# A change to a kernel

A Trainium2 kernel in raw Bass. Each change is traced through the code before it is run; then its result is given, and at the end why.

## The inputs

From the reference program:

~~~python
D_MODEL = 1024
BATCH = 1
SEQ = 1024
DEPTH = 2
GRID_W = 64
CTX_LEN = 256
N_EVEN = (DEPTH + 1) // 2
N_ODD = DEPTH // 2
MOD_CHUNKS = 6
EPS = 1e-6
CHUNK = 128
GMLP_GROUP_W = 128
D_GMLP = D_MODEL // 2
GMLP_GROUPS = D_GMLP // GMLP_GROUP_W
FOURIER_GROUP_W = 128
D_FOURIER = D_MODEL // 2
FOURIER_GROUPS = D_FOURIER // FOURIER_GROUP_W
EVEN_IN = 2 * D_GMLP + D_FOURIER
EVEN_MIX = D_GMLP + D_FOURIER
HEAD_DIM = 64
N_HEADS = (D_MODEL // 2) // HEAD_DIM
N_KV_HEADS = 2
Q_PER_KV = N_HEADS // N_KV_HEADS
WINDOW = 128
ATT_BLOCK = 128
AXIS_DIM = HEAD_DIM // 2
ROPE_BASE = 10000.0
D_CONV = D_MODEL // 2
CONV_WIDTH = 3
Q_W = N_HEADS * HEAD_DIM
KV_W = N_KV_HEADS * HEAD_DIM
ODD_SPLITS = (Q_W, Q_W + KV_W, Q_W + 2 * KV_W, Q_W + 2 * KV_W + D_CONV, Q_W + 2 * KV_W + 2 * D_CONV)
ODD_IN = Q_W + 2 * KV_W + 3 * D_CONV
ODD_MIX = Q_W + D_CONV
N_EXPERTS = 64
TOP_K = 6
D_EXPERT = 256
D_SHARED = 256
ROUTED_SCALE = 2.5
EXPERT_BLOCK = 128
_drawn_inputs = setup_inputs
def setup_inputs(seed: int = 0) -> dict:
    key = jax.random.key(seed)
    k = jax.random.split(key, 26)
    d = D_MODEL
    def nrm(kk, shape, scale):
        return jax.random.normal(kk, shape, jnp.float32) * scale
    return {
        "x": nrm(k[0], (BATCH, SEQ, d), 1.0),
        "c": nrm(k[1], (BATCH, d), 1.0),
        "ctx": nrm(k[2], (BATCH, CTX_LEN, d), 1.0),
        "c_ctx": nrm(k[3], (d,), 1.0),
        "ada_w": nrm(k[4], (DEPTH, d, MOD_CHUNKS * d), 0.01),
        "ada_b": nrm(k[5], (DEPTH, MOD_CHUNKS * d), 0.02),
        "norm1_g": 1.0 + nrm(k[6], (DEPTH, d), 0.02),
        "norm2_g": 1.0 + nrm(k[7], (DEPTH, d), 0.02),
        "ev_w_in": nrm(k[8], (N_EVEN, d, EVEN_IN), d ** -0.5),
        "ev_w_s": nrm(k[9], (N_EVEN, GMLP_GROUPS, CHUNK, CHUNK), CHUNK ** -0.5),
        "ev_b_s": 1.0 + nrm(k[10], (N_EVEN, GMLP_GROUPS, CHUNK), 0.02),
        "ev_w_out": nrm(k[11], (N_EVEN, EVEN_MIX, d), EVEN_MIX ** -0.5),
        "od_w_in": nrm(k[12], (N_ODD, d, ODD_IN), d ** -0.5),
        "od_q_norm_g": 1.0 + nrm(k[13], (N_ODD, HEAD_DIM), 0.02),
        "od_k_norm_g": 1.0 + nrm(k[14], (N_ODD, HEAD_DIM), 0.02),
        "od_sink": nrm(k[15], (N_ODD, N_HEADS), 0.5),
        "od_conv_w": nrm(k[16], (N_ODD, CONV_WIDTH, D_CONV), CONV_WIDTH ** -0.5),
        "od_w_out": nrm(k[17], (N_ODD, ODD_MIX, d), ODD_MIX ** -0.5),
        "router_w": nrm(k[18], (DEPTH, d, N_EXPERTS), d ** -0.5),
        "router_b": nrm(k[19], (DEPTH, N_EXPERTS), 0.01),
        "exp_w_gate": nrm(k[20], (DEPTH, N_EXPERTS, d, D_EXPERT), d ** -0.5),
        "exp_w_up": nrm(k[21], (DEPTH, N_EXPERTS, d, D_EXPERT), d ** -0.5),
        "exp_w_down": nrm(k[22], (DEPTH, N_EXPERTS, D_EXPERT, d), D_EXPERT ** -0.5),
        "sh_w_gate": nrm(k[23], (DEPTH, d, D_SHARED), d ** -0.5),
        "sh_w_up": nrm(k[24], (DEPTH, d, D_SHARED), d ** -0.5),
        "sh_w_down": nrm(k[25], (DEPTH, D_SHARED, d), D_SHARED ** -0.5),
    }
def setup_inputs(seed=0):
    import zlib
    import numpy as np
    out = dict(_drawn_inputs(seed))
    spreads = {}
    factors = {'ctx': 4.28,
     'c_ctx': 2.861,
     'norm1_g': 3.633,
     'ev_b_s': 5.468,
     'od_q_norm_g': 49.982,
     'od_k_norm_g': 48.606,
     'od_sink': 8.0,
     'norm2_g': 3.302}
    for name, (base, spread) in spreads.items():
        noise = np.random.default_rng([zlib.crc32(name.encode()), seed]).standard_normal(out[name].shape)
        drawn = base * np.exp(spread * noise) if base else spread * noise
        out[name] = __import__('jax').numpy.asarray(drawn.astype(out[name].dtype))
    for name, factor in factors.items():
        out[name] = (out[name] * factor).astype(out[name].dtype)
    return out
~~~

## The kernel

This version passes the check below. Parts that the changes do not touch are left out, as marked.

~~~python
from contextlib import ExitStack
import numpy as np
import concourse.bass as bass
from concourse import mybir
F32, BF16, I32, U32 = mybir.dt.float32, mybir.dt.bfloat16, mybir.dt.int32, mybir.dt.uint32
ALU = mybir.AluOpType
ACT = mybir.ActivationFunctionType
AX = mybir.AxisListType
ds = bass.ds
P = 128
D = 1024
KT = D // P
SEQ, CTX = 1024, 256
LT, CT = SEQ // P, CTX // P
NT = LT + CT
TOK = SEQ + CTX
# ... lines 17 to 19 left out
HEADS, KVH, DH = 8, 2, 64
QW, KVW = HEADS * DH, KVH * DH
ODD_IN = QW + 2 * KVW + 3 * HALF
ROPE = DH // 4
NE, TOPK, DE = 64, 6, 256
SCALE_ROUTED = 2.5
MOD = 6 * D
BANK = 512
# ... lines 28 to 36 left out
RING = 4
W_COLS = 20480
class Machine:
    def __init__(self, nc, ctx, io):
        self.nc, self.ctx, self.io, self.sems = nc, ctx, io, {}
        def sb(name, shape, dt=F32):
            return ctx.enter_context(nc.sbuf_tensor(name, shape, dt))
        self.ht = sb("ht", [P, KT * TOK])
        self.arena = sb("arena", [P, W_COLS + KT * TOK])
        self.w = self.arena[:, 0:W_COLS]
        self.mx = self.arena[:, W_COLS:W_COLS + KT * TOK]
        self.bc = sb("bc", [P, 4 * D])
        self.gt = sb("gt", [P, 2 * D])
        self.st = sb("st", [P, 2 * D])
        self.kv = sb("kv", [P, NT * 2 * KVW])
        self.ident = sb("ident", [P, P])
        self.ones = sb("ones", [P, P], BF16)
        self.before = sb("before", [P, P], BF16)
# ... lines 55 to 61 stand in the diff
        self.slots = sb("slots", [P, TABLE, 2], I32)
        self.index = self.kv[:, NT * NE:NT * NE + 4].bitcast(I32)
        self.regs = self.kv[0:1, 1024:1024 + 3 * P].bitcast(I32)
        self.ps = ctx.enter_context(nc.psum_tensor("ps", [P, 8 * BANK], F32))
        def dram(name, shape, dt=F32):
            return nc.dram_tensor(name, shape, dt).ap()
        self.modrow = dram("modrow", [2, 2, MOD])
        self.xres = dram("xres", [TOK, D])
        self.h2 = dram("h2", [TOK + P, D])
# ... lines 71 to 73 left out
        self.stage_done = self.sem("stage_done")
    def sem(self, name):
        if name not in self.sems:
            self.sems[name] = self.ctx.enter_context(self.nc.semaphore(name))
        return self.sems[name]
    def bank(self, n, cols=BANK):
        return self.ps[:, n * BANK:n * BANK + cols]
# ... lines 81 to 83 left out
def wait_some(eng, sem, value):
    if not (isinstance(value, int) and value == 0):
        eng.wait_ge(sem, value)
def settle(eng, sem):
    eng.sem_inc(sem)
def bcast(row, parts=P):
    return row.partition_broadcast(parts)
def along(ap, axis, shape):
    return ap.unsqueeze(axis).broadcast_to(shape)
class Stage:
    def __init__(self, m):
        self.m, self.nc = m, m.nc
        self.mine = []
    def signals(self, stage, names):
        return [self.own(f"{stage}_{name}") for name in names.split()]
    def own(self, name):
        self.mine.append(self.m.sem(name))
        return self.mine[-1]
    def sync(self, sp):
        pass
    def pool(self, pool):
        pass
# ... lines 106 to 111 left out
class Setup(Stage):
    def __init__(self, m):
        super().__init__(m)
        self.made, self.loaded, self.stored = self.signals("setup", "made loaded stored")
    def sync(self, sp):
        m, io = self.m, self.m.io
        sp.dma_start(m.st[:, 0:KT], io["c"].rearrange("o (p k) -> (o p) k", k=KT)).then_inc(self.loaded, 16)
        sp.dma_start(m.st[:, KT:2 * KT], io["c_ctx"].rearrange("(p k) -> p k", k=KT)).then_inc(self.loaded, 16)
        sp.wait_ge(self.made, 1)
        sp.dma_start(m.h2[DUMMY:DUMMY + P, :], m.bc[:, 0:D]).then_inc(self.stored, 16)
        sp.dma_start(m.y[DUMMY:DUMMY + P, :], m.bc[:, 0:D]).then_inc(self.stored, 16)
        sp.wait_ge(self.stored, 32)
# ... lines 124 to 135 stand in the diff
        g.memset(m.band[:, :], 0.0)
        g.iota(m.iota_e[:, :], [[1, NE]], base=0, channel_multiplier=0, allow_small_or_imprecise_dtypes=True)
        g.iota(m.iota_blk[:, :], [[0, 1]], base=0, channel_multiplier=P, allow_small_or_imprecise_dtypes=True)
        pool.drain()
        g.affine_select(out=m.ident[:, :], in_=m.ident[:, :], compare_op=ALU.not_equal, fill=1.0, base=0,
                        pattern=[[-1, P]], channel_multiplier=1)
        g.affine_select(out=m.before[:, :], in_=m.before[:, :], compare_op=ALU.is_gt, fill=0.0, base=0,
                        pattern=[[1, P]], channel_multiplier=-1)
        g.affine_select(out=m.band[:, 0:P], in_=m.band[:, 0:P], compare_op=ALU.is_ge, fill=MASKED, base=0,
                        pattern=[[1, P]], channel_multiplier=-1)
# ... lines 146 to 204 stand in the diff
        self.wl = self.own(f"in_w")
        if layer == 0:
            self.win, self.cols, self.tiles = EVEN_IN, [(HALF, HALF)], range(NT)
        else:
            self.win, self.cols, self.tiles = ODD_IN, [(0, QW), (QW, 2 * KVW)], range(NT)
    def weights(self):
        return self.m.w[:, 0:KT * self.win].rearrange("p (k n) -> p k n", k=KT)
    def parts(self, t):
        return self.cols if self.layer == 0 or t < LT else self.cols[1:]
# ... lines 214 to 223 left out
    def sync(self, sp):
        m, io, L = self.m, self.m.io, self.layer
        win = io["ev_w_in" if L == 0 else "od_w_in"][0].rearrange("(p k) n -> p k n", k=KT)
        for i, (row, seg) in enumerate(((0, 1), (0, 0), (1, 1), (1, 0))):
            sp.dma_start(m.bc[:, i * D:(i + 1) * D],
                         bcast(m.modrow[L, row, seg * D:(seg + 1) * D])).then_inc(self.mods, 16)
# ... lines 230 to 261 left out
    def act(self, act):
        m, a = self.m, self.nc.scalar
        for t in range(NT + 2):
# ... lines 265 to 278 left out
            if t >= 2:
                u = t - 2
                act.wait_ge(self.rows, u + 1)
                for i in range(2 - len(self.parts(u)), 2):
                    part = self.cols[i] if len(self.cols) == 2 else self.cols[0]
# ... lines 284 to 320 left out
        m, te = self.m, self.nc.tensor
# ... lines 322 to 345 left out
        last = te.transpose(m.ps[:, bank * BANK + k * P:bank * BANK + (k + 1) * P], by_slab[:, k, :], m.ident[:, :])
    return last
TOKEN_CHUNKS = [(0, 512), (512, 512), (1024, 256)]
class EvenProjections(Stage):
    def __init__(self, m):
        super().__init__(m)
        self.ws, self.wst, self.wst_sb, self.gelu_v, self.stats = self.signals("ev", "ws wst wst_sb gelu_v stats")
        self.std, self.vn, self.product, self.done, self.spatial = self.signals("ev", "std vn product done spatial")
        self.gated, self.bias = self.signals("ev", "gated bias")
    def sync(self, sp):
        m, io = self.m, self.m.io
# ... lines 357 to 368 left out
        m, te = self.m, self.nc.tensor
# ... lines 370 to 394 left out
        for q, (_, slab, c0, n) in enumerate(self.chunks()):
# ... lines 396 to 405 left out
    def dve(self, dve):
# ... lines 407 to 422 left out
        for i in range(G):
            part = self.v_rows()[:, i * P:(i + 1) * P]
# ... lines 425 to 428 left out
        bias = m.st[:, 0:512].rearrange("p (g n) -> p g n", g=4)
# ... lines 430 to 436 left out
class Fourier(Stage):
    H = SEQ // 2
    def __init__(self, m):
        super().__init__(m)
        self.tables, self.channel, self.spread_a, self.spread_d, self.cosine = self.signals("fft", "tables channel spread_a spread_d cosine")
        self.sine, self.sin_sb, self.folded, self.ctx_sum, self.ctx_out = self.signals("fft", "sine sin_sb folded ctx_sum ctx_out")
    def sync(self, sp):
        m, io = self.m, self.m.io
# ... lines 445 to 452 left out
        m, te = self.m, self.nc.tensor
# ... lines 454 to 491 left out
    def act(self, act):
        m, a = self.m, self.nc.scalar
        for t in range(NT):
            act.wait_ge(self.channel, t + 1)
            a.copy(self.spectrum(t)[:, 0:512], m.bank(2 * (t % 2))).then_inc(self.spread_a, 1)
        for g in range(4):
# ... lines 498 to 500 left out
            a.copy(m.st[:, (g % 2) * 512:(g % 2 + 1) * 512], m.bank(3 * (g % 2) + 1)).then_inc(self.sin_sb, 1)
        for g in range(4):
            act.wait_ge(self.ctx_sum, g + 1)
            a.copy(m.mx[:, (4 + g) * TOK + SEQ:(5 + g) * TOK], m.bank(6 + g % 2, CTX)).then_inc(self.ctx_out, 1)
    def dve(self, dve):
        m, v, H = self.m, self.nc.vector, self.H
        for t in range(NT):
            dve.wait_ge(self.channel, t + 1)
            v.tensor_copy(self.spectrum(t)[:, 512:1024], m.bank(2 * (t % 2) + 1)).then_inc(self.spread_d, 1)
        for g in range(4):
            out = m.mx[:, (4 + g) * TOK:(4 + g) * TOK + SEQ]
            cosines, sines = m.bank(3 * (g % 2)), m.st[:, (g % 2) * 512:(g % 2 + 1) * 512]
            dve.wait_ge(self.cosine, g + 1)
            dve.wait_ge(self.sin_sb, g + 1)
# ... lines 515 to 534 stand in the diff
        return self.m.w[:, self.W_Y + (t % 2) * D:self.W_Y + (t % 2 + 1) * D]
    def x(self, t):
        return self.m.st[:, (t % 2) * D:(t % 2 + 1) * D]
    def load_weights(self, sp):
        m, io, L = self.m, self.m.io, self.layer
        wout = io["ev_w_out" if L == 0 else "od_w_out"][0].rearrange("(k p) n -> p k n", p=P)
        sp.dma_start(m.w[:, 0:KT * D].rearrange("p (k n) -> p k n", k=KT), wout).then_inc(self.wl, 16)
        sp.dma_start(m.w[:, self.W_ROUTER:self.W_HROW].rearrange("p (k n) -> p k n", k=KT),
                     io["router_w"][L].rearrange("(p k) n -> p k n", k=KT)).then_inc(self.wl, 16)
    def sync(self, sp):
        m, io, L = self.m, self.m.io, self.layer
        self.load_weights(sp)
        for i, (row, seg) in enumerate(((0, 4), (0, 3), (1, 4), (1, 3))):
            sp.dma_start(m.bc[:, i * D:(i + 1) * D],
                         bcast(m.modrow[L, row, seg * D:(seg + 1) * D])).then_inc(self.mods, 16)
        for row in range(2):
            sp.dma_start(m.gt[:, row * D:(row + 1) * D],
                         bcast(m.modrow[L, row, 2 * D:3 * D])).then_inc(self.mods, 16)
        n = self.tiles
        for t in range(n + 1):
            if t < n:
                tok = slice(t * P, (t + 1) * P)
                if t >= 2:
                    sp.wait_ge(self.hready, t - 1)
                    sp.wait_ge(self.xs[t % 2], 16 * (t // 2))
# ... lines 560 to 563 left out
                sp.dma_start(self.x(t), src).then_inc(self.xl[t % 2], 16)
            if t >= 1:
                u = t - 1
                tok = slice(u * P, (u + 1) * P)
                sp.wait_ge(self.x_new, u + 1)
                sp.dma_start(m.xres[tok, :], self.x(u)).then_inc(self.xs[u % 2], 16)
                sp.wait_ge(self.hready, u + 1)
                sp.dma_start(m.h2[tok, :], self.hrow(u)).then_inc(self.hs[u % 2], 16)
        for i in range(2):
            sp.wait_ge(self.xs[i], 8 * n)
            sp.wait_ge(self.hs[i], 8 * n)
    def act(self, act):
        m, a = self.m, self.nc.scalar
        n = self.tiles
        for t in range(n + 2):
            if t < n:
                act.wait_ge(self.x_new, t + 1)
                act.drain()
                a.activation(m.w[:, self.W_JUNK:self.W_JUNK + D], self.x(t), ACT.Square,
                             accum_out=m.ss[:, t:t + 1]).then_inc(self.squared, 1)
                act.wait_ge(self.varied, t + 1)
                a.activation(m.rstd[:, t:t + 1], m.rstd[:, t:t + 1], ACT.Sqrt).then_inc(self.rooted, 1)
            if 1 <= t <= n:
                u = t - 1
                act.wait_ge(self.transposed, u + 1)
                a.copy(self.ht_part(u, 0), m.bank(4).rearrange("p (k n) -> p k n", k=4)).then_inc(self.hta, 1)
# ... lines 590 to 596 stand in the diff
    def dve(self, dve):
        m, v = self.m, self.nc.vector
# ... lines 599 to 604 stand in the diff
                b = 2 * (t % 2) * BANK
                v.tensor_tensor(self.ytmp(t), m.ps[:, b:b + D], m.gt[:, c * D:(c + 1) * D], ALU.mult).then_inc(self.gated_y, 1)
                dve.wait_ge(self.xl[t % 2], 16 * (t // 2 + 1))
                dve.drain()
                v.tensor_tensor(self.x(t), self.x(t), self.ytmp(t), ALU.add).then_inc(self.x_new, 1)
                dve.wait_ge(self.squared, t + 1)
                v.tensor_scalar(m.rstd[:, t:t + 1], m.ss[:, t:t + 1], 1.0 / D, EPS, ALU.mult, ALU.add).then_inc(self.varied, 1)
                dve.wait_ge(self.rooted, t + 1)
# ... lines 613 to 620 left out
                v.tensor_tensor(self.hrow(t), self.hrow(t), m.bc[:, (2 * c + 1) * D:(2 * c + 2) * D],
                                ALU.add).then_inc(self.hready, 1)
            if t >= 1:
                u = t - 1
                dve.wait_ge(self.transposed, u + 1)
                v.tensor_copy(self.ht_part(u, 1), m.bank(5).rearrange("p (k n) -> p k n", k=4)).then_inc(self.htd, 1)
    def pe(self, pe):
        m, te = self.m, self.nc.tensor
        n = self.tiles
        pe.wait_ge(self.wl, 32)
        wout = m.w[:, 0:KT * D].rearrange("p (k n) -> p k n", k=KT)
        router = m.w[:, self.W_ROUTER:self.W_HROW].rearrange("p (k n) -> p k n", k=KT)
        for t in range(n + 2):
            if t < n:
                if t >= 2:
                    pe.wait_ge(self.gated_y, t - 1)
                for h in range(2):
                    for k in range(KT):
# ... lines 639 to 652 stand in the diff
                u = t - 1
                pe.wait_ge(self.hready, u + 1)
                if u >= 1:
                    pe.wait_ge(self.hta, u)
                    pe.wait_ge(self.htd, u)
                transpose_rows(te, m, self.hrow(u), 4).then_inc(self.transposed, 1)
class OddProjections(Stage):
    ROPE_AT = KT * ODD_IN
    GAIN_AT = ROPE_AT + 2 * LT * 2 * ROPE
    STD_AT = GAIN_AT + 2 * DH
    NSTD = LT * HEADS + NT * KVH
    CONV_AT = STD_AT + NSTD
    QTMP_AT = 20480 - 2 * QW
# ... lines 666 to 672 stand in the diff
        sp.dma_start(m.w[:, self.ROPE_AT:self.ROPE_AT + 2 * n], io["rope"]).then_inc(self.tables, 16)
        sp.dma_start(m.w[:, self.GAIN_AT:self.GAIN_AT + DH], bcast(io["od_q_norm_g"][0])).then_inc(self.tables, 16)
        sp.dma_start(m.w[:, self.GAIN_AT + DH:self.GAIN_AT + 2 * DH], bcast(io["od_k_norm_g"][0])).then_inc(self.tables, 16)
# ... lines 676 to 688 left out
        m, te = self.m, self.nc.tensor
        w = m.w[:, 0:KT * ODD_IN].rearrange("p (k n) -> p k n", k=KT)
        users = (self.gin_out, self.z_out, self.out_done)
        for n, (_, _, col, half) in enumerate(self.products()):
# ... lines 693 to 712 left out
    def dve(self, dve):
# ... lines 714 to 738 left out
        gain = m.w[:, self.GAIN_AT:self.GAIN_AT + 2 * DH]
# ... lines 740 to 773 left out
        for half in range(2):
# ... lines 775 to 787 left out
        for half in range(2):
# ... lines 789 to 793 left out
class Attention(Stage):
# ... lines 795 to 803 left out
    def __init__(self, m):
        super().__init__(m)
        self.sink, self.padded, self.kt_made, self.keys_sb, self.q_row = self.signals("att", "sink padded kt_made keys_sb q_row")
        self.q_t, self.q_sb, self.scored, self.unloaded, self.maxed = self.signals("att", "q_t q_sb scored unloaded maxed")
        self.exped, self.turned, self.pt_sb, self.product, self.o_sb = self.signals("att", "exped turned pt_sb product o_sb")
        self.o_t, self.o_out, self.pe_settled = self.signals("att", "o_t o_out pe_settled")
# ... lines 810 to 826 left out
    def tiles(self, eng, body):
# ... lines 828 to 833 left out
        m, io = self.m, self.m.io
        sp.dma_start(self.negated_sink(), bcast(io["od_sink"][0])).then_inc(self.sink, 16)
    def pool(self, pool):
        m, g = self.m, self.nc.gpsimd
        for h in range(KVH):
            g.memset(m.ht[0:DH, h * self.KCOLS:h * self.KCOLS + P], 0.0)
            g.memset(m.ht[0:DH, h * self.KCOLS + (LT + 1) * P:h * self.KCOLS + (LT + 2) * P], 0.0)
        vr = self.v_rows().rearrange("p (t c) -> p t c", c=KVW)
        g.memset(vr[:, 0, :], 0.0)
        g.memset(vr[:, LT + 1, :], 0.0)
        kv = m.kv[:, :].rearrange("p (t c) -> p t c", t=NT)
        g.tensor_copy(vr[:, 1:LT + 1, :], kv[:, 0:LT, KVW:])
        g.tensor_copy(vr[:, LT + 2:, :], kv[:, LT:, KVW:])
        masks = m.w[:, self.MASK_AT:self.SMALL_AT].rearrange("p (i c) -> p i c", i=3)
        for i in range(3):
            g.tensor_copy(masks[:, i, :], m.band[:, :])
        pool.drain()
        g.memset(masks[:, 0, 0:P], MASKED)
        g.memset(masks[:, 2, 2 * P:], MASKED)
        pool.drain()
        g.memset(m.gt[:, 1024:1025], 0.0).then_inc(self.padded, 1)
        for t in range(2):
            g.tensor_copy(m.gt[:, t * QW:(t + 1) * QW], m.bc[:, t * QW:(t + 1) * QW]).then_inc(self.q_row, 1)
        with pool.Fori(0, (LT - 2) // 2) as u:
            for half in range(2):
                t = 2 * u + (2 + half)
                pool.wait_ge(self.q_t, 4 * u + 2 * (half + 1))
                g.tensor_copy(m.gt[:, half * QW:(half + 1) * QW], m.bc[:, ds(t * QW, QW)]).then_inc(self.q_row, 1)
    def transpose_q(self, pe, t, tp, half):
        m, te = self.m, self.nc.tensor
# ... lines 864 to 871 left out
        m, te = self.m, self.nc.tensor
# ... lines 873 to 880 left out
        m, te = self.m, self.nc.tensor
# ... lines 882 to 892 left out
        m, te = self.m, self.nc.tensor
# ... lines 894 to 898 left out
        m, te = self.m, self.nc.tensor
# ... lines 900 to 904 left out
        for half in range(2):
# ... lines 906 to 1031 left out
class Route(Stage):
# ... lines 1033 to 1036 left out
    SIG, SEL, OH, PR, MASKF, MASKB = 0, 640, 1280, 5120, 8960, 9600
    SCATTER_FROM = 4
    def __init__(self, m, layer, tiles, experts):
        super().__init__(m)
        self.shared_w, self.bias, self.gate_up, self.silu_done, self.h_made = self.signals("route", "shared_w bias gate_up silu_done h_made")
        self.h_t, self.ht_sb, self.down, self.y_sb, self.sig = self.signals("route", "h_t ht_sb down y_sb sig")
        self.mask, self.ranked, self.default_made, self.default_stored, self.placed = self.signals("route", "mask ranked default_made default_stored placed")
        self.table, self.expert_out, self.regs_in = self.signals("route", "table expert_out regs_in")
        self.ys = [self.own(f"route_y{i}") for i in range(2)]
        self.scattered = m.sem(f"route_scattered_{layer}")
        self.layer, self.n, self.experts = layer, tiles, experts
    def gt(self, at, n):
        return self.m.gt[:, at:at + n]
    def sync(self, sp):
        m, io, L, n = self.m, self.m.io, self.layer, self.n
        for part in expert_parts(m, 2 * SLOT, io["sh_w_gate"][L], io["sh_w_up"][L], io["sh_w_down"][L]):
# ... lines 1053 to 1075 left out
    def pool(self, pool):
        m, g, n = self.m, self.nc.gpsimd, self.n
        g.iota(m.slots[:, :, 0], [[1, TABLE]], base=0, channel_multiplier=TABLE)
        ent = self.gt(self.ENT, n * TOPK * 2).bitcast(I32).rearrange("p (i c) -> p i c", c=2)
        g.iota(ent[:, :, 0].rearrange("p (t k) -> p t k", k=TOPK), [[P, n], [0, TOPK]], base=0, channel_multiplier=1)
        g.memset(self.gt(self.ONES, NE), 1.0).then_inc(self.default_made, 1)
        start, done = self.SCATTER_FROM, 0
        for t in range(n):
            pool.wait_ge(self.silu_done, 2 * t + 2)
            if t:
                pool.wait_ge(self.h_t, t)
            g.tensor_tensor(m.st[:, D + 512:D + 768], m.st[:, D:D + 256], m.st[:, D + 256:D + 512],
                            ALU.mult).then_inc(self.h_made, 1)
            if t < start:
                continue
            if t == start:
                pool.wait_ge(self.placed, 1)
                pool.wait_ge(self.default_stored, 16)
            upto = n * TOPK * (t - start + 1) // (n - start)
            for i in range(done, upto):
                g.indirect_dma_start(out=m.slot_table, out_offset=bass.IndirectOffsetOnAxis(
                    ap=self.gt(self.DK + i, 1).bitcast(I32), axis=0), in_=ent[:, i, :], in_offset=None).then_inc(self.scattered, 16)
            done = upto
# ... lines 1099 to 1101 left out
        m, te, n = self.m, self.nc.tensor, self.n
# ... lines 1103 to 1123 left out
        m, te, n = self.m, self.nc.tensor, self.n
# ... lines 1125 to 1154 left out
    def dve(self, dve):
        m, v, n = self.m, self.nc.vector, self.n
        N = n * TOPK
        mx = lambda at, k: m.mx[:, at:at + k]
# ... lines 1159 to 1177 left out
        product = mx(self.PR, N * NE).rearrange("p (i e) -> p i e", e=NE)
# ... lines 1179 to 1236 left out
    both = w.rearrange("p (h k n) -> p k h n", h=2, k=KT)
    for k in range(KT):
        last = te.matmul(bank.rearrange("p (h n) -> p h n", h=2), tile(k), both[:, k], start=(k == 0), stop=(k == KT - 1))
# ... lines 1240 to 1242 left out
def down_product(te, m, h_t, w, bank):
    down = w.rearrange("p (k n) -> p k n", k=2)
    for half in range(2):
        for k in range(2):
            last = te.matmul(m.bank(bank + half), h_t[:, k * P:(k + 1) * P], down[:, k, half * BANK:(half + 1) * BANK],
# ... lines 1248 to 1255 stand in the diff
        self.layer, self.nblk = layer, blocks_bound(tiles * P)
        self.wl = [self.own(f"moe_w{i}") for i in range(RING)]
        self.xl = [m.sem(f"moe_rows{i}_{layer}") for i in range(2)]
        self.added = m.sem(f"moe_added_{layer}")
    def load(self, sp, e, slot):
        io, L = self.m.io, self.layer
        for dst, src in expert_parts(self.m, slot * SLOT, *(
                io[f"exp_w_{s}"][L, ds(e, 1)].rearrange("o r n -> (o r) n") for s in ("gate", "up", "down"))):
            sp.dma_start(dst, src).then_inc(self.wl[slot], 16)
    def used(self, eng):
        return eng.value_load(self.m.regs[0:1, 2 * P:2 * P + 1], min_val=1, max_val=self.nblk)
    def blocks(self, eng, body):
        used = self.used(eng)
        body(0, 0, True)
        with eng.Fori(0, self.nblk // 2) as i:
            for half in range(2):
                b = 2 * i + (1 + half)
                with eng.If(b < used):
                    body(b, 1 - half, False)
        return eng.value_load(self.m.regs[0:1, 2 * P + 1:2 * P + 2], min_val=0, max_val=self.nblk - 1)
    def sync(self, sp):
# ... lines 1277 to 1282 stand in the diff
                first = sp.value_load(m.regs[0:1, ds(P + e - (RING - 1), 1)], min_val=0, max_val=self.nblk)
                sp.wait_ge(self.down, first + 1)
                self.load(sp, e, slot)
        for slot in range(RING):
            sp.wait_ge(self.wl[slot], 48 * NE // RING + 1)
    def rows(self, parity):
        return self.m.bc[:, parity * D:(parity + 1) * D]
    def rows_t(self, parity):
        return self.m.bc[:, (2 + parity) * D:(3 + parity) * D]
    def pool(self, pool):
# ... lines 1293 to 1298 left out
        def fetch(b, parity, taken):
            take_index(b, parity, taken)
            g.indirect_dma_start(out=self.rows(parity), out_offset=None, in_=m.h2, in_offset=bass.IndirectOffsetOnAxis(
                ap=m.index[:, parity:parity + 1], axis=0)).then_inc(self.xl[parity], 16)
        def scatter(b, i):
# ... lines 1304 to 1307 left out
            g.indirect_dma_start(out=m.y, out_offset=bass.IndirectOffsetOnAxis(ap=m.index[:, i:i + 1], axis=0),
                                 in_=m.st[:, 0:D], in_offset=None, compute_op=ALU.add).then_inc(self.added, 16)
# ... lines 1310 to 1319 left out
        final = self.blocks(pool, body)
# ... lines 1321 to 1332 left out
    def pe(self, pe):
        m, te = self.m, self.nc.tensor
# ... lines 1335 to 1363 left out
        final = self.blocks(pe, body)
        turn_h(final)
        down(final, expert(final))
    def gate(self, b):
        return self.m.slots[:, ds(b, 1), 1:2].rearrange("p b c -> p (b c)").bitcast(F32)
    def act(self, act):
# ... lines 1370 to 1391 left out
        final = self.blocks(act, body)
        h_out(final)
        y_out(final)
    def dve(self, dve):
# ... lines 1396 to 1399 left out
        def y_out(b):
            dve.wait_ge(self.down, b + 2)
            wait_some(dve, self.added, 16 * b)
            v.tensor_scalar(m.st[:, 512:1024], m.bank(5), self.gate(b), None, ALU.mult).then_inc(self.y_d, 1)
        half_d(0, 0)
        def body(b, parity, first):
            dve.wait_ge(self.silu_done, b + 1)
            wait_some(dve, self.h_t, b)
            v.tensor_tensor(m.st[:, D + 256:D + 512], m.st[:, D:D + 256], m.bank(0)[:, 256:512], ALU.mult).then_inc(self.h_made, 1)
            half_d(b + 1, 1 - parity)
            if not first:
# ... lines 1411 to 1457 stand in the diff
            for n, stage in enumerate(stages):
                stage.sync(sp)
                m.meet(sp, 2 * n + 1)
# ... lines 1461 to 1511 left out
def kernel(**inputs):
# ... lines 1513 to 1517 left out
    io = {name: nc.dram_tensor(name, a.shape, mybir.dt.from_np(a.dtype), kind="ExternalInput").ap()
          for name, a in arrays.items()}
    io["out"] = nc.dram_tensor("out", (1, SEQ, D), F32, kind="ExternalOutput").ap()
    build(nc, io)
    return run_bass_kernel_spmd(nc, [arrays], core_ids=[0]).results[0]["out"]
~~~

## The check

Each version is built for the chip and then run in the instruction-level simulator with its race detector on. The run must end, and the outputs must be finite and agree with the reference within bounds. A version can fail by a data race, a semaphore race, a deadlock, NaN or inf, wrong values, a read of memory that it has not written, or a refusal by the build. The simulator fills memory that was never written with NaN and refuses most reads of bytes that still belong to an earlier tile.

## Change 1, to the kernel above

~~~diff
--- before.py
+++ after.py
@@ -55,7 +55,7 @@
         self.iota_e = sb("iota_e", [P, NE])
         self.iota_blk = sb("iota_blk", [P, 1])
         self.band = sb("band", [P, 3 * P])
-        self.cond = sb("cond", [P, KT, 2])
+        self.cond = sb("cond", [P, KT, 32])
         self.ss = sb("ss", [P, NT])
         self.rstd = sb("rstd", [P, NT])
         self.logits = self.kv[:, 0:NT * NE].rearrange("p (t e) -> p t e", e=NE)
@@ -124,12 +124,14 @@
     def act(self, act):
         m = self.m
         act.wait_ge(self.loaded, 32)
-        self.nc.scalar.activation(m.cond[:, :, :].rearrange("p k c -> p c k"),
+        act.wait_ge(self.made, 2)
+        self.nc.scalar.activation(m.cond[:, :, 0:2].rearrange("p k c -> p c k"),
                                   m.st[:, 0:2 * KT].rearrange("p (c k) -> p c k", c=2), ACT.Silu)
     def pool(self, pool):
         m, nc = self.m, self.nc
         g = nc.gpsimd
         g.memset(m.bc[:, 0:D], 0.0).then_inc(self.made, 1)
+        g.memset(m.cond[:, :, :], 0.0).then_inc(self.made, 1)
         g.memset(m.ident[:, :], 0.0)
         g.memset(m.ones[:, :], 1.0)
         g.memset(m.before[:, :], 1.0)
@@ -146,59 +148,66 @@
         g.affine_select(out=m.band[:, 2 * P:], in_=m.band[:, 2 * P:], compare_op=ALU.is_ge, fill=MASKED, base=0,
                         pattern=[[-1, P]], channel_multiplier=1)
 class Modulation(Stage):
-    CHUNKS = MOD // BANK
-    RING = 5
+    SLAB = MOD
+    RING = 3
+    GROUPS = 4
+    COLS = MOD // GROUPS
     def __init__(self, m, layer):
         super().__init__(m)
-        self.product, self.evacuated, self.ready, self.rows, self.stored = self.signals("mod", "product evacuated ready rows stored")
+        self.product, self.rows, self.ready, self.stored = self.signals("mod", "product rows ready stored")
         self.layer = layer
-        self.chunk = [self.own(f"mod_chunk{i}") for i in range(self.RING)]
-    def wchunk(self, j):
-        s = (j % self.RING) * KT * BANK
-        return self.m.w[:, s:s + KT * BANK].rearrange("p (k n) -> p k n", k=KT)
+        self.slab = [self.own(f"mod_slab{i}") for i in range(self.RING)]
+    def wslab(self, k):
+        s = (k % self.RING) * self.SLAB
+        return self.m.w[:, s:s + self.SLAB]
     def sync(self, sp):
         m, io, L = self.m, self.m.io, self.layer
         w = io["ada_w"][L].rearrange("(p k) n -> p k n", k=KT)
-        for j in range(self.CHUNKS):
-            if j >= self.RING:
-                sp.wait_ge(self.product, j - self.RING + 1)
-            sp.dma_start(self.wchunk(j), w[:, :, j * BANK:(j + 1) * BANK]).then_inc(self.chunk[j % self.RING], 16)
-            if j == 0:
-                sp.dma_start(m.mx[0:2, 0:MOD], bcast(io["ada_b"][L], 2)).then_inc(self.rows, 16)
-                sp.dma_start(m.mx[0:2, MOD:MOD + D], bcast(io["norm1_g"][L], 2)).then_inc(self.rows, 16)
-                sp.dma_start(m.mx[0:2, MOD + D:MOD + 2 * D], bcast(io["norm2_g"][L], 2)).then_inc(self.rows, 16)
+        for k in range(KT):
+            if k >= self.RING:
+                sp.wait_ge(self.product, k - self.RING + 1)
+            sp.dma_start(self.wslab(k), w[:, k, :]).then_inc(self.slab[k % self.RING], 16)
+            if k == 0:
+                for g in range(self.GROUPS):
+                    part = slice(32 * g, 32 * g + 32)
+                    sp.dma_start(m.mx[part, 0:self.COLS],
+                                 bcast(io["ada_b"][L, g * self.COLS:(g + 1) * self.COLS], 32)).then_inc(self.rows, 16)
+                    gain = io["norm1_g" if g < 2 else "norm2_g"][L, (g % 2) * BANK:(g % 2 + 1) * BANK]
+                    sp.dma_start(m.mx[part, self.COLS:self.COLS + BANK], bcast(gain, 32)).then_inc(self.rows, 16)
         sp.wait_ge(self.ready, 1)
-        sp.dma_start(m.modrow[L], m.ht[0:2, 0:MOD]).then_inc(self.stored, 16)
-        sp.wait_ge(self.stored, 16)
+        for g in range(self.GROUPS):
+            sp.dma_start(m.modrow[L, :, g * self.COLS:(g + 1) * self.COLS],
+                         m.ht[32 * g:32 * g + 2, 0:self.COLS]).then_inc(self.stored, 16)
+        sp.wait_ge(self.stored, 64)
     def pe(self, pe):
-        m = self.m
-        for j in range(self.CHUNKS):
-            pe.wait_ge(self.chunk[j % self.RING], 16 * (j // self.RING + 1))
-            if j >= 4:
-                pe.wait_ge(self.evacuated, j - 3)
-            for k in range(KT):
-                last = self.nc.tensor.matmul(m.bank(j % 4)[0:2, :], m.cond[:, k, :], self.wchunk(j)[:, k, :],
-                                             start=(k == 0), stop=(k == KT - 1))
+        m, te = self.m, self.nc.tensor
+        for k in range(KT):
+            pe.wait_ge(self.slab[k % self.RING], 16 * (k // self.RING + 1))
+            for q in range(self.COLS // BANK):
+                for g in range(self.GROUPS):
+                    c = g * self.COLS + q * BANK
+                    last = te.matmul(m.ps[32 * g:32 * g + 32, q * BANK:(q + 1) * BANK], m.cond[:, k, :],
+                                     self.wslab(k)[:, c:c + BANK], start=(k == 0), stop=(k == KT - 1))
             last.then_inc(self.product, 1)
     def dve(self, dve):
         m, v = self.m, self.nc.vector
-        row = m.ht[0:2, 0:MOD]
-        dve.wait_ge(self.rows, 48)
-        for j in range(self.CHUNKS):
-            c = slice(j * BANK, (j + 1) * BANK)
-            dve.wait_ge(self.product, j + 1)
-            v.tensor_tensor(row[:, c], m.bank(j % 4)[0:2, :], m.mx[0:2, c], ALU.add).then_inc(self.evacuated, 1)
-        dve.drain()
-        for i, g in ((1, 0), (4, 1)):
-            part = row[:, i * D:(i + 1) * D]
-            last = v.scalar_tensor_tensor(part, part, 1.0, m.mx[0:2, MOD + g * D:MOD + (g + 1) * D], ALU.add, ALU.mult)
+        row = m.ht[:, 0:self.COLS]
+        dve.wait_ge(self.rows, 16 * 2 * self.GROUPS)
+        dve.wait_ge(self.product, KT)
+        v.tensor_tensor(row, m.ps[:, 0:self.COLS], m.mx[:, 0:self.COLS], ALU.add)
+        dve.drain()
+        for g in range(self.GROUPS):
+            c = slice(2 * BANK, 3 * BANK) if g % 2 == 0 else slice(0, BANK)
+            part = row[32 * g:32 * g + 32, c]
+            last = v.scalar_tensor_tensor(part, part, 1.0, m.mx[32 * g:32 * g + 32, self.COLS:self.COLS + BANK],
+                                          ALU.add, ALU.mult)
         last.then_inc(self.ready, 1)
 class NormIn(Stage):
     def __init__(self, m, layer):
         super().__init__(m)
-        self.mods, self.xfree, self.squared, self.varied, self.rooted = self.signals("in", "mods xfree squared varied rooted")
-        self.hready, self.transposed, self.hta, self.htd, self.rows = self.signals("in", "hready transposed hta htd rows")
-        self.rows_out, self.x_new = self.signals("in", "rows_out x_new")
+        self.mods, self.x_new, self.squared, self.varied, self.rooted = self.signals("norm", "mods x_new squared varied rooted")
+        self.hready, self.transposed, self.hta, self.htd = self.signals("norm", "hready transposed hta htd")
+        self.rows, self.rows_out = self.signals("in", "rows rows_out")
         self.layer = layer
         self.xl = [self.own(f"in_x{i}") for i in range(2)]
         self.xs = [self.own(f"in_xs{i}") for i in range(2)]
@@ -515,20 +524,92 @@
             v.tensor_tensor(out[:, 0:H], cosines, sines, ALU.subtract)
             v.tensor_copy(out[:, H:H + 1], m.bank(3 * (g % 2) + 2, 1))
             v.tensor_tensor(out[:, SEQ - 1:H:-1], cosines[:, 1:H], sines[:, 1:H], ALU.add).then_inc(self.folded, 1)
+class SideModulation:
+    STEPS = 24
+    RING = 3
+    AT = 13824
+    GAIN_AT = AT + 3 * 4 * BANK
+    ROW_AT = NT * NE
+    def __init__(self, m, own, layer):
+        self.m, self.nc, self.layer = m, m.nc, layer
+        self.product, self.rows, self.passed, self.evacuated = (own(f"side_{x}") for x in ("product", "rows", "passed", "evacuated"))
+        self.ready, self.stored = own("side_ready"), own("side_stored")
+        self.chunk = [own(f"side_chunk{i}") for i in range(self.RING)]
+    def wchunk(self, i):
+        s = self.AT + (i % self.RING) * 4 * BANK
+        return self.m.w[:, s:s + 4 * BANK]
+    def row(self):
+        return self.m.kv[:, self.ROW_AT:self.ROW_AT + 3 * BANK]
+    def gain(self):
+        return self.m.w[:, self.GAIN_AT:self.GAIN_AT + BANK]
+    def pool(self, pool):
+        m, io, L, g = self.m, self.m.io, self.layer, self.nc.gpsimd
+        bias = io["ada_b"][L].rearrange("(q g n) -> g q n", q=3, g=4)
+        w = io["ada_w"][L].rearrange("(p k) n -> p k n", k=KT)
+        for i in range(self.STEPS):
+            q, k = divmod(i, KT)
+            if i >= self.RING:
+                pool.wait_ge(self.product, i - self.RING + 1)
+            g.dma_start(self.wchunk(i), w[:, k, q * 4 * BANK:(q + 1) * 4 * BANK]).then_inc(self.chunk[i % self.RING], 16)
+            if i == 0:
+                for s in range(4):
+                    part = slice(32 * s, 32 * s + 32)
+                    g.dma_start(self.row()[part, :].rearrange("p (q n) -> p q n", q=3), bcast(bias[s], 32)).then_inc(self.rows, 16)
+                    of = io["norm2_g" if s < 2 else "norm1_g"][L, (s % 2) * BANK:(s % 2 + 1) * BANK]
+                    g.dma_start(self.gain()[part, :], bcast(of, 32)).then_inc(self.rows, 16)
+        pool.wait_ge(self.ready, 1)
+        out = m.modrow[L].rearrange("r (q g n) -> g r q n", q=3, g=4)
+        for s in range(4):
+            g.dma_start(out[s], self.row()[32 * s:32 * s + 2, :].rearrange("p (q n) -> p q n", q=3)).then_inc(self.stored, 16)
+        pool.wait_ge(self.stored, 64)
+    def steps_in(self, t):
+        q, part = divmod(t, 3)
+        return range(KT * q + 3 * part, KT * q + min(3 * part + 3, KT)) if q < 3 else range(0)
+    def step(self, pe, i):
+        m, te = self.m, self.nc.tensor
+        q, k = divmod(i, KT)
+        pe.wait_ge(self.chunk[i % self.RING], 16 * (i // self.RING + 1))
+        if k == 0 and q:
+            pe.wait_ge(self.evacuated, q)
+        for s in range(4):
+            last = te.matmul(m.ps[32 * s:32 * s + 32, 7 * BANK:8 * BANK], m.cond[:, k, :],
+                             self.wchunk(i)[:, s * BANK:(s + 1) * BANK], start=(k == 0), stop=(k == KT - 1))
+        last.then_inc(self.product, 1)
+    def take(self, dve, q):
+        m, v = self.m, self.nc.vector
+        if q == 0:
+            dve.wait_ge(self.rows, 128)
+        dve.wait_ge(self.product, KT * (q + 1))
+        part = self.row()[:, q * BANK:(q + 1) * BANK]
+        v.tensor_tensor(part, m.bank(7), part, ALU.add).then_inc(self.evacuated, 1)
+        if q == 1:
+            return
+        half = slice(64, 128) if q == 0 else slice(0, 64)
+        dve.wait_ge(self.evacuated, q + 1)
+        last = v.scalar_tensor_tensor(part[half, :], part[half, :], 1.0, self.gain()[half, :], ALU.add, ALU.mult)
+        if q == 2:
+            last.then_inc(self.ready, 1)
 class MixOut(Stage):
     def __init__(self, m, layer, tiles):
         super().__init__(m)
-        self.mods, self.wl, self.product, self.gated_y, self.x_new = self.signals("out", "mods wl product gated_y x_new")
-        self.squared, self.varied, self.rooted, self.hready, self.transposed = self.signals("out", "squared varied rooted hready transposed")
-        self.hta, self.htd, self.logit, self.logit_out = self.signals("out", "hta htd logit logit_out")
+        self.mods, self.x_new, self.squared, self.varied, self.rooted = self.signals("norm", "mods x_new squared varied rooted")
+        self.hready, self.transposed, self.hta, self.htd = self.signals("norm", "hready transposed hta htd")
+        self.wl, self.product, self.gated_y, self.logit, self.logit_out = self.signals("out", "wl product gated_y logit logit_out")
         self.layer, self.tiles = layer, tiles
         self.xl = [self.own(f"out_x{i}") for i in range(2)]
         self.xs = [self.own(f"out_s{i}") for i in range(2)]
         self.hs = [self.own(f"out_h{i}") for i in range(2)]
+        self.side = SideModulation(m, self.own, 1) if layer == 0 else None
+    def logit_bank(self, t):
+        c = 6 * BANK + (t % 2) * NE
+        return self.m.ps[:, c:c + NE]
     W_ROUTER = KT * D
     W_HROW = W_ROUTER + KT * NE
     W_Y = W_HROW + 2 * D
     W_JUNK = W_Y + 2 * D
+    def pool(self, pool):
+        if self.side:
+            self.side.pool(pool)
     def hrow(self, t):
         return self.m.w[:, self.W_HROW + (t % 2) * D:self.W_HROW + (t % 2 + 1) * D]
     def ytmp(self, t):
@@ -590,7 +671,7 @@
             if t >= 2:
                 u = t - 2
                 act.wait_ge(self.logit, u + 1)
-                a.copy(m.logits[:, u, :], m.bank(6 + u % 2, NE)).then_inc(self.logit_out, 1)
+                a.copy(m.logits[:, u, :], self.logit_bank(u)).then_inc(self.logit_out, 1)
     def ht_part(self, t, half):
         m = self.m
         return m.ht[:, half * 4 * TOK:(half + 1) * 4 * TOK].rearrange("p (k n) -> p k n", k=4)[:, :, t * P:(t + 1) * P]
@@ -599,6 +680,10 @@
         n = self.tiles
         dve.wait_ge(self.mods, 96)
         for t in range(n + 1):
+            if self.side:
+                for q in range(3):
+                    if t == 3 * (q + 1):
+                        self.side.take(dve, q)
             if t < n:
                 c = 0 if t < LT else 1
                 dve.wait_ge(self.product, t + 1)
@@ -639,14 +724,17 @@
                         last = te.matmul(m.bank(2 * (t % 2) + h), m.mx[:, k * TOK + t * P:k * TOK + (t + 1) * P],
                                          wout[:, k, h * BANK:(h + 1) * BANK], start=(k == 0), stop=(k == KT - 1))
                 last.then_inc(self.product, 1)
+                if self.side:
+                    for i in self.side.steps_in(t):
+                        self.side.step(pe, i)
             if t >= 2:
                 u = t - 2
                 pe.wait_ge(self.hta, u + 1)
                 pe.wait_ge(self.htd, u + 1)
-                if u >= 2:
-                    pe.wait_ge(self.logit_out, u - 1)
+                if u >= 1:
+                    pe.wait_ge(self.logit_out, u)
                 for k in range(KT):
-                    last = te.matmul(m.bank(6 + u % 2, NE), m.ht[:, k * TOK + u * P:k * TOK + (u + 1) * P],
+                    last = te.matmul(self.logit_bank(u), m.ht[:, k * TOK + u * P:k * TOK + (u + 1) * P],
                                      router[:, k, :], start=(k == 0), stop=(k == KT - 1))
                 last.then_inc(self.logit, 1)
             if 1 <= t <= n:
@@ -666,7 +754,7 @@
     def __init__(self, m):
         super().__init__(m)
         self.tables, self.means, self.std, self.product, self.gin_out = self.signals("odd", "tables means std product gin_out")
-        self.z_out, self.out_done, self.padded = self.signals("odd", "z_out out_done padded")
+        self.z_out, self.out_done = self.signals("odd", "z_out out_done")
     def sync(self, sp):
         m, io = self.m, self.m.io
         n = LT * 2 * ROPE
@@ -1248,8 +1336,9 @@
                              start=(k == 0), stop=(k == 1))
     return last
 class Experts(Stage):
-    def __init__(self, m, layer, tiles):
+    def __init__(self, m, layer, tiles, output=None):
         super().__init__(m)
+        self.output = output
         self.index, self.x_t, self.xt_a, self.xt_d, self.gate_up = self.signals("moe", "index x_t xt_a xt_d gate_up")
         self.silu_done, self.h_made, self.h_t, self.ht_sb, self.down = self.signals("moe", "silu_done h_made h_t ht_sb down")
         self.y_a, self.y_d, self.pool_settled = self.signals("moe", "y_a y_d pool_settled")
@@ -1277,6 +1366,8 @@
         m = self.m
         for e in range(2, RING):
             self.load(sp, e, e)
+        if self.output:
+            self.output.early(sp)
         with sp.Fori(1, NE // RING) as i:
             for slot in range(RING):
                 e = RING * i + slot
@@ -1411,47 +1502,63 @@
                 y_out(b - 1)
         y_out(self.blocks(dve, body))
 class Output(Stage):
+    ON_POOL = (2, 5, 7)
     def __init__(self, m):
         super().__init__(m)
-        self.gate, self.gated, self.ready = self.signals("final", "gate gated ready")
-        self.xl = [self.own(f"final_x{i}") for i in range(2)]
-        self.xs = [self.own(f"final_s{i}") for i in range(2)]
+        self.scaled_d, self.scaled_p, self.ready_d, self.ready_p = self.signals("final", "scaled_d scaled_p ready_d ready_p")
+        self.out_done = self.own("final_out")
+        self.yl = [self.own(f"final_y{t}") for t in range(LT)]
+        self.xl = m.sem("final_x")
     def x(self, t):
-        return self.m.bc[:, (t % 2) * D:(t % 2 + 1) * D]
+        return self.m.ht[:, t * D:(t + 1) * D]
     def y(self, t):
-        return self.m.bc[:, (2 + t % 2) * D:(3 + t % 2) * D]
+        return self.m.w[:, t * D:(t + 1) * D]
+    def gate(self):
+        return self.m.ht[:, LT * D:(LT + 1) * D]
+    def early(self, sp):
+        m = self.m
+        sp.dma_start(self.gate(), bcast(m.modrow[1, 0, 5 * D:6 * D])).then_inc(self.xl, 16)
+        for t in range(LT):
+            sp.dma_start(self.x(t), m.xres[t * P:(t + 1) * P, :]).then_inc(self.xl, 16)
     def sync(self, sp):
         m, out = self.m, self.m.io["out"]
-        sp.dma_start(m.gt[:, 0:D], bcast(m.modrow[1, 0, 5 * D:6 * D])).then_inc(self.gate, 16)
-        for t in range(LT + 1):
-            if t < LT:
-                if t >= 2:
-                    sp.wait_ge(self.xs[t % 2], 16 * (t // 2))
-                    sp.wait_ge(self.ready, t - 1)
-                sp.dma_start(self.x(t), m.xres[t * P:(t + 1) * P, :]).then_inc(self.xl[t % 2], 16)
-                sp.dma_start(self.y(t), m.y[t * P:(t + 1) * P, :]).then_inc(self.xl[t % 2], 16)
-            if t:
-                u = t - 1
-                sp.wait_ge(self.ready, u + 1)
-                sp.dma_start(out[0, u * P:(u + 1) * P, :], self.x(u)).then_inc(self.xs[u % 2], 16)
-        for i in range(2):
-            sp.wait_ge(self.xs[i], 16 * LT // 2)
+        for t in range(LT):
+            sp.dma_start(self.y(t), m.y[t * P:(t + 1) * P, :]).then_inc(self.yl[t], 16)
+        done_d = done_p = 0
+        for t in range(LT):
+            if t in self.ON_POOL:
+                done_p += 1
+                sp.wait_ge(self.ready_p, done_p)
+            else:
+                done_d += 1
+                sp.wait_ge(self.ready_d, done_d)
+            sp.dma_start(out[0, t * P:(t + 1) * P, :], self.x(t)).then_inc(self.out_done, 16)
+        sp.wait_ge(self.out_done, 16 * LT)
+    def pool(self, pool):
+        m, g = self.m, self.nc.gpsimd
+        pool.wait_ge(self.xl, 16 * (LT + 1))
+        for i, t in enumerate(self.ON_POOL):
+            pool.wait_ge(self.yl[t], 16)
+            g.tensor_tensor(self.y(t), self.y(t), self.gate(), ALU.mult).then_inc(self.scaled_p, 1)
+            pool.wait_ge(self.scaled_p, i + 1)
+            g.tensor_tensor(self.x(t), self.x(t), self.y(t), ALU.add).then_inc(self.ready_p, 1)
     def dve(self, dve):
         m, v = self.m, self.nc.vector
-        dve.wait_ge(self.gate, 16)
-        for t in range(LT):
-            dve.wait_ge(self.xl[t % 2], 32 * (t // 2 + 1))
-            v.tensor_tensor(self.y(t), self.y(t), m.gt[:, 0:D], ALU.mult)
-            dve.drain()
-            v.tensor_tensor(self.x(t), self.x(t), self.y(t), ALU.add).then_inc(self.ready, 1)
+        dve.wait_ge(self.xl, 16 * (LT + 1))
+        for i, t in enumerate(x for x in range(LT) if x not in self.ON_POOL):
+            dve.wait_ge(self.yl[t], 16)
+            v.tensor_tensor(self.y(t), self.y(t), self.gate(), ALU.mult).then_inc(self.scaled_d, 1)
+            dve.wait_ge(self.scaled_d, i + 1)
+            v.tensor_tensor(self.x(t), self.x(t), self.y(t), ALU.add).then_inc(self.ready_d, 1)
 def build(nc, io, upto=99):
     with ExitStack() as ctx:
         m = Machine(nc, ctx, io)
-        experts = [Experts(m, 0, NT), Experts(m, 1, LT)]
+        output = Output(m)
+        experts = [Experts(m, 0, NT), Experts(m, 1, LT, output)]
         stages = [Setup(m), Modulation(m, 0), NormIn(m, 0), EvenProjections(m), Fourier(m), MixOut(m, 0, NT),
                   Route(m, 0, NT, experts[0]), experts[0],
-                  Modulation(m, 1), NormIn(m, 1), OddProjections(m), Attention(m), MixOut(m, 1, LT),
-                  Route(m, 1, LT, experts[1]), experts[1], Output(m)][:upto]
+                  NormIn(m, 1), OddProjections(m), Attention(m), MixOut(m, 1, LT),
+                  Route(m, 1, LT, experts[1]), experts[1], output][:upto]
         block = ctx.enter_context(nc.Block())
         @block.sync
         def _(sp):
~~~

### Trace

1. The diff, hunk by hunk.
   - `cond` grows from 2 to 32 columns per k.
   - Setup: Pool zeroes `cond` and increments `made` a second time. ACT waits for `made` 2 and writes columns 0:2.
   - Modulation: 24 column chunks become 8 row slabs. Four column tiles of 32 outputs use banks 0-2, and bias and gains are replicated into `mx`.
   - NormIn: semaphores are renamed to `norm_*`, and `xfree` is dropped.
   - New SideModulation (24 steps) in MixOut layer 0: Pool DMAs, bank 7, `w` from 13824, `kv` from 640. MixOut shares `norm_*`, and the logits share bank 6.
   - OddProjections drops `padded`.
   - Experts(1) calls `output.early`, which fills `ht`.
   - Output splits its arithmetic between DVE and Pool.
   - `Modulation(m, 1)` leaves the stage list.

2. Space. `cond` is now 8*32*4 = 1024 bytes. The sum is 40960 (`ht`) + 122880 (`arena`) + 16384 + 8192 + 8192 + 10240 (`kv`) = 206848. `ident`, `ones`, `before`, `iota_e` and `band` add 512+256+256+256+1536 = 2816, giving 209664. With `cond` it is 210688, and about 160 padded bytes for the small tensors make about 210850. The Trainium skill gives about 208 KiB usable, 212992 bytes. `slots` takes 8*TABLE. The definition of TABLE is left out, but a block bound near 60 + 64 gives about 1 KiB, total near 211900. It appears to fit.

3. Setup. `made` reaches 1 after the `bc` memset and 2 after the `cond` memset, both on Pool's queue. SP's `wait_ge(self.made, 1)` guards `bc`, which is the first memset. Could ACT's write meet the memset? `act.wait_ge(self.made, 2)` orders them. Columns 2..31 stay zero, so the spare PSUM rows become exact zeros.

4. Modulation slabs. Ring 3 * 6144 = 18432 columns, below 20480. k=0,1,2 load freely. k=3 waits `product` 1 and overwrites slab 0; k=7 waits 5 and overwrites slab 1, last read at k=4. PE at k=7 waits slab[1] for 16*(7//3+1) = 48, the third load into that slot. Loads into one slot never overlap, because the next is issued only after PE consumed the former.

5. Do the four tiles clear each other's accumulation? Each output is `m.ps[32 * g:32 * g + 32, bank q]`, one whole quadrant. The skill's PSUM page says `first_mm` clears one bank times the quadrants written, and column tiles may share a bank. `start` at k=0 thus touches only its own group. Start partitions 0/32/64/96 with M=32 are legal tile positions, and N is 512.

6. DVE in Modulation. `rows` gets 8 DMAs, 128 = 16*2*4. `wait_ge(self.product, KT)` makes PE finish before all three banks are read. Every partition of `mx` columns 0:2048 is filled by the broadcasts. Scale segment 1 is columns 1024..2047: group 0 local 1024:1536 and group 1 local 0:512, with norm1 halves 0 and 1. Segment 4 is 4096..5119: group 2 local 1024:1536 and group 3 local 0:512, with norm2. That matches `c`. The add and the scaling have `dve.drain()` between them. Both SBUF inputs of the scaling start in the same quadrant. Four stores give 64.

7. Side memory. `W_JUNK` = 12800 and ends at 13824, which is `AT`. Three slots of 2048 end at 19968, and the gain takes 512 up to 20480 exactly. `row` covers `kv` 640..2175, while logits use 0..639. `index` (640) and `regs` (1024) alias it but belong to Route and Experts, beyond the stage meeting. No overlap inside this stage is printed.

8. Side layout. Column (4q+g)*512. For q=0, g=2,3 this is 1024..2047, partitions 64:128, gain norm1 (s >= 2). For q=2, g=0,1 it is 4096..5119, partitions 0:64, norm2 (s < 2). `half` and `of` agree. Bias "(q g n) -> g q n" and the output "g r q n" use the same order; shapes are [32,3,512] and [2,3,512].

9. Does the side work deadlock? PE runs steps 0-2, 3-5, 6-7 at t=0,1,2, then 8-10 at t=3. Step 8 waits `evacuated` 1, given by DVE `take(0)` at t=3, before DVE waits for product 4. `take(0)` needs 8 steps, complete at PE t=2. DVE reaches t=3 after `transposed` 2, which PE gives at the end of t=2 after `hready` 2 from DVE t=1. PE t=3 also waits `gated_y` 2, from DVE t=1. Middle: step 16 at PE t=6 waits `evacuated` 2 from `take(1)` at DVE t=6, whose 16 steps ended at PE t=5. Last: `take(2)` at t=9 needs 24, ended at PE t=8; the DVE loop reaches t=10. Pool's chunk 3 waits step 0, and chunk 23 waits `product` 21. No cycle appears.

10. Bank 7 conflict? PE does not start group q (q >= 1) before `pe.wait_ge(self.evacuated, q)`, and DVE reads it only after `product` 8(q+1). The in-place scaling follows `dve.wait_ge(self.evacuated, q + 1)`, a completion wait on the add. `ready` comes from the last DVE operation, after the q=0 and q=1 writes on that FIFO engine, and Pool stores only then.

11. Logits in bank 6. Two 64-column halves share a bank, so PE writing u against ACT reading u-1 would collide. The new `if u >= 1: pe.wait_ge(self.logit_out, u)` requires the copy of u-1. PE t=3 needs `logit_out` 1, from ACT t=2 after `logit` 1 of PE t=2; no cycle. The clearing `start` can only hit finished groups.

12. Shared `norm_*` names. NormIn and MixOut are separate stages. Stage names were already reused across layers (`in_*`, `out_*`), so stage ends must reset what `own` lists, and the side names go through MixOut's `own`. The reset lines are left out. No printed line uses `xfree`, or `padded` in OddProjections. Named semaphores total about 155 over the printed lines, below the 256 on the core, of which some are reserved.

13. Removed `Modulation(m, 1)`. NormIn(1) now follows experts[0] directly. The old order already put Output straight after experts[1], reading `m.y`, so that ending covers the scatters. `modrow[1]` is stored under `pool.wait_ge(self.stored, 64)` in MixOut(0), before its first reader.

14. Early loads. Gate plus eight tiles take 9*1024 = 9216 of 10240 `ht` columns. `xres` for layer 1 is stored and waited in MixOut(1). Do Experts touch `ht`? Printed on-chip accesses use `bc`, `st`, `slots`, `regs`, `index`, arena slots and PSUM; some of its lines are left out. `final_x` is taken with `m.sem`, so no stage list clears it, and 9 DMAs give 144, awaited in full by both engines.

15. Output. DVE takes tiles 0,1,3,4,6 and Pool 2,5,7. Each `yl[t]` is one semaphore for one DMA. Each add waits on its own scale (`scaled_d`/`scaled_p` i+1). SP stores tile 7 at `ready_p` 3 and tile 6 at `ready_d` 5. All Pool operands are SBUF. `y(t)` ends at 8192 in `w`, whose expert weights are finished at the meeting.

16. Weighing. No fault follows from the printed lines. The riskiest new access is the four-tile accumulation in bank 7 read by DVE, closed by `pe.wait_ge(self.evacuated, q)` and `dve.wait_ge(self.product, KT * (q + 1))`. The remaining doubt is an unseen use of `ht` in Experts or a builder limit. The version is expected to pass.

Verdict before the run: it passes the check (chance of passing: 84 in 100).

### Result

The version passed the check. It also gave the right result on a Trainium2 chip.

## Why change 1 passed

A near version failed with a data race:

~~~text
PsumBankConflict: PSUM bank conflict (core 0): PE WRITE(ps) and the earlier Activation READ(ps) both use PSUM bank 6, partitions 0-31, and nothing orders them: the earlier instruction is Activation instruction #94 and engine PE is only synchronized with Activation instructions through #93.
Prior Instruction I-2183 : ACT TensorCopy wait:S[out_logit]>=1 out=[dt.float32@kv_set:[[2560, 128], [1, 64]]] in=[dt.float32@ps_set+3072:[[4096, 128], [1, 64]]]  update:S[out_logit_out]++1
[cut]
~~~

From that version to this one:

~~~diff
--- before.py
+++ after.py
@@ -732,6 +732,6 @@
                 pe.wait_ge(self.hta, u + 1)
                 pe.wait_ge(self.htd, u + 1)
-                if u >= 2:
-                    pe.wait_ge(self.logit_out, u - 1)
+                if u >= 1:
+                    pe.wait_ge(self.logit_out, u)
                 for k in range(KT):
                     last = te.matmul(self.logit_bank(u), m.ht[:, k * TOK + u * P:k * TOK + (u + 1) * P],
~~~

The easiest break is the logit product. `logit_bank` puts both logit slots in one bank: `c = 6 * BANK + (t % 2) * NE`, so tiles u and u-1 use different columns of bank 6. PE must not write tile u while ACT still copies tile u-1. The new `if u >= 1: pe.wait_ge(self.logit_out, u)` ensures that, since `logit_out` reaches u only when the copy of u-1 has completed.

The near version kept `if u >= 2: pe.wait_ge(self.logit_out, u - 1)`. Its message shows an ACT read at `ps_set+3072`, which is 6*512 plus 0, with `wait:S[out_logit]>=1` and output at the start of `kv_set`: the copy for u=0. The PE write is likely the product for u=1, which had no `logit_out` wait at all. PE was synchronized through #93 and the copy is #94.

In the kernel before the change, the same weaker wait was enough because `m.bank(6 + u % 2, NE)` alternated banks. Bank 7 has since gone to the side products.

The rule comes from the message and the Trainium skill's PSUM page: two engines on one bank and quadrant must be ordered, even at disjoint columns.

The trace in hindsight. The forecast was right. Step 11 decided it: it names the write of u against the read of u-1 in bank 6 and quotes the line that closes it, which the near run confirms. Step 1 has one false number: the old Modulation had `MOD // BANK` = 6144 / 512 = 12 column chunks, not 24, and no later step rests on it. Recounted: 210688 bytes with `cond`; side buffers ending at 20480; `take(2)` needing 24 steps that end at PE t=8; 144 on `final_x`.

Step 16 ranks bank 7 as the riskiest access, while the near failure lies in bank 6; both were closed. Step 2 guessed TABLE, step 12 inferred the semaphore reset, and step 14 rested on left-out Experts lines for `ht`. The pass settles that the build accepts the space and that the simulator found no conflict on `ht`; the chip run gave the right result.

To carry over. When a change folds two alternating PSUM banks into columns of one bank, check that the writer waits for the other engine's read of the immediately preceding tile, not only the one two back.
